# A change to a kernel

A Trainium2 kernel in raw Bass for eight cores. Each change is traced through the code before it is run; then its result is given, and at the end why.

## The inputs

From the reference program:

~~~python
D_MODEL = 1024
BATCH = 1
SEQ = 128
DEPTH = 1
DEC_BATCH = 1
DEC_SEQ = 2048
PAST_LEN = 256
GRID_W = 64
CHUNK = 128
D_A = 1024
H_A = 4
DH_A = D_A // H_A
D_B = 1024
G_B = 4
DG_B = D_B // G_B
N_IF = 2 * 2 * H_A
N_IN = 5 * D_A + N_IF + 3 * D_B + 2 * D_MODEL
EPS = 1e-6
kernel_name = "hybrid_mlstm_gmlp_diffusion_step"
_drawn_inputs = setup_inputs
def setup_inputs(seed: int = 0) -> dict:
    key = jax.random.key(seed)
    ks = jax.random.split(key, 20)
    nrm = lambda k, shape, s: jax.random.normal(k, shape, jnp.float32) * s
    f_bias = jnp.linspace(3.0, 6.0, H_A, dtype=jnp.float32)
    b_if = jnp.stack([nrm(ks[9], (DEPTH, 2, H_A), 0.1),
                      f_bias + nrm(ks[10], (DEPTH, 2, H_A), 0.1)], axis=2)
    return {
        "x_prompt": nrm(ks[0], (BATCH, SEQ, D_MODEL), 1.0),
        "x_sample": nrm(ks[1], (DEC_BATCH, DEC_SEQ, D_MODEL), 1.0),
        "c": nrm(ks[2], (DEC_BATCH, D_MODEL), 1.0),
        "state_C": nrm(ks[3], (DEC_BATCH, DEPTH, 2, H_A, DH_A, DH_A), 0.5),
        "state_n": nrm(ks[4], (DEC_BATCH, DEPTH, 2, H_A, DH_A), 0.5),
        "state_m": nrm(ks[5], (DEC_BATCH, DEPTH, 2, H_A), 1.0),
        "c_ctx": nrm(ks[6], (D_MODEL,), 1.0),
        "norm_g": 1.0 + nrm(ks[7], (DEPTH, D_MODEL), 0.02),
        "w_ada": nrm(ks[8], (DEPTH, D_MODEL, 3 * D_MODEL), 0.5 * D_MODEL ** -0.5),
        "b_ada": nrm(ks[11], (DEPTH, 3 * D_MODEL), 0.02),
        "w_in": nrm(ks[12], (DEPTH, D_MODEL, N_IN), D_MODEL ** -0.5),
        "b_if": b_if,
        "g_sgu": 1.0 + nrm(ks[13], (DEPTH, D_B), 0.02),
        "w_s": nrm(ks[14], (DEPTH, G_B, CHUNK, CHUNK), CHUNK ** -0.5),
        "b_s": 1.0 + nrm(ks[15], (DEPTH, G_B, CHUNK), 0.1),
        "w_proj_a": nrm(ks[16], (DEPTH, D_A, D_MODEL), D_A ** -0.5),
        "w_proj_b": nrm(ks[17], (DEPTH, D_B, D_MODEL), D_B ** -0.5),
        "w_out": nrm(ks[18], (DEPTH, D_MODEL, D_MODEL), D_MODEL ** -0.5),
        "norm_f": 1.0 + nrm(ks[19], (D_MODEL,), 0.02),
    }
def setup_inputs(seed=0):
    import zlib
    import numpy as np
    out = dict(_drawn_inputs(seed))
    spreads = {}
    factors = {'state_C': 8.0,
     'state_n': 4.378,
     'state_m': 6.591,
     'g_sgu': 8.0,
     'b_s': 4.942,
     'norm_f': 2.84}
    for name, (base, spread) in spreads.items():
        noise = np.random.default_rng([zlib.crc32(name.encode()), seed]).standard_normal(out[name].shape)
        drawn = base * np.exp(spread * noise) if base else spread * noise
        out[name] = __import__('jax').numpy.asarray(drawn.astype(out[name].dtype))
    for name, factor in factors.items():
        out[name] = (out[name] * factor).astype(out[name].dtype)
    return out
~~~

## The kernel

This version passes the check below. Parts that the changes do not touch are left out, as marked.

~~~python
from contextlib import ExitStack
import numpy as np
import concourse.bass as bass
from concourse import mybir
F32 = mybir.dt.float32
F32R = mybir.dt.float32r
ALU = mybir.AluOpType
ACT = mybir.ActivationFunctionType
AX = mybir.AxisListType
CORES = 8
P = 128
D = 1024
KT = D // P
H = 4
DH = D // H
DV = DH + 2
DE = DH + 1
HT = DH // P
N_IF = 4 * H
LAT = 16
OWNC = LAT // CORES
OWN = OWNC * P
CTXO = P // CORES
TOK = CTXO + OWN
REM = LAT - OWNC
NCH = 1 + OWNC + REM
HO = TOK + P
NU = 2 + REM // 2
PAIRS = KT // 2
PER_PAIR = 4
MOD_UNITS = PAIRS * PER_PAIR
# ... lines 32 to 39 left out
MOD_LATE = 12
UNIT = 1024
# ... lines 42 to 44 left out
        self.kind, self.j, self.g, self.units, self.i, self.p = kind, j, g, units, i, i % 2
def make_steps():
    steps, unit = [], 0
# ... lines 48 to 54 stand in the diff
        units = list(range(unit, unit + n))
        unit += n
# ... lines 57 to 59 left out
STEPS, UNITS = make_steps()
FIRST = {}
for _s in STEPS:
    FIRST.setdefault(_s.kind, _s.i)
GROUPS = REM // 2
LATE = FIRST["vb"]
LAST_KV = LATE - 1
# ... lines 67 to 75 left out
def spills_before(slot, n):
    return sum(m < n and at == slot for m, (_, at) in SPILL.items())
# ... lines 78 to 97 stand in the diff
                  ("rolemask", 2 * REM * H), ("cmask", 2 * CTXO), ("cupto", 2 * CTXO), ("pair_if", N_IF), ("b_if", N_IF), ("m0", 2 * H),
                  ("g_sgu", KT), ("norm_f", KT)):
    CONST[_name] = (_at, _at + _n)
    _at += _n
N_CONST = _at
N_FIRST = CONST["norm_g"][1]
def build(nc):
    def given(name, shape):
        return nc.dram_tensor(name, shape, F32, kind="ExternalInput").ap()
    def result(name, shape):
# ... lines 108 to 114 stand in the diff
    x_rem = given("x_rem", [REM, P, KT, P])
    c_cols = given("c_cols", [P, KT, 2])
    consts = given("consts", [P, N_CONST])
# ... lines 118 to 122 left out
    state0 = given("state0", [H, P, 2, HT, DE])
    y_out = result("y_out", [P, KT, TOK])
# ... lines 125 to 131 stand in the diff
        return top.enter_context(nc.semaphore(name))
    def sb(stack, name, shape, dt=F32):
        return stack.enter_context(nc.sbuf_tensor(name, shape, dt))
    with top:
        def same_place(stack, *tensors):
            made = []
            for name, shape, dt in tensors[:-1]:
                with nc.sbuf_tensor(name, shape, dt) as t:
# ... lines 140 to 143 left out
        cst = sb(top, "cst", [P, N_CONST])
        hown_raw, hown = zip(*(raw_and_part(top, f"hown{r}", [P, KT, HO]) for r in range(2)))
# ... lines 146 to 159 stand in the diff
        X = sb(top, "X", [P, 2, NCH, H])
        EX = sb(top, "EX", [P, 2 * REM * H + 4 * H])
# ... lines 162 to 170 left out
        ident, ones, pair_if, sum_parts = (const(n) for n in ("ident", "ones", "pair_if", "sum_parts"))
# ... lines 172 to 175 left out
        b_ada, norm_g, g_sgu, norm_f = (const(n) for n in ("b_ada", "norm_g", "g_sgu", "norm_f"))
# ... lines 177 to 180 left out
        with ExitStack() as st:
            x0 = sb(st, "x0", [P, KT, TOK])[:, :, :]
# ... lines 183 to 186 left out
            wif = sb(st, "wif", [P, KT, N_IF])[:, :, :]
# ... lines 188 to 190 left out
            mod_a = sb(st, "mod_a", [P, MOD_LATE, UNIT])
        hrem_raw, hrem = zip(*(raw_and_part(early, f"hrem{r}", [P, REM, KT, P]) for r in range(2)))
# ... lines 193 to 199 stand in the diff
            stage = [t[:, :, :] for t in stage_t]
        with ExitStack() as st:
            GS = sb(st, "GS", [P, NCH, 2, 2, H])
            AB = sb(st, "AB", [P, 2, NCH, H])
            TM, SI, WD = (sb(st, n, [P, 2, REM, H])[:, :, :, :] for n in ("TM", "SI", "WD"))
            GS, AB = GS[:, :, :, :, :], AB[:, :, :, :]
        state = [sb(early, f"run_state{s}", [P, 2, HT, DE])[:, :, :, :] for s in range(2)]
# ... lines 207 to 212 stand in the diff
        vN = sb(late, "vN", [P, OWNC + 1, H, DE])
        qT = sb(late, "qT", [P, KT, TOK])
        Sh = [sb(late, f"Sh{s}", [P, 2, HT, DE]) for s in range(2)]
        gateA, yahi = raw_and_part(late, "yahi", [P, KT, TOK])
        yT, uz, yblo = same_place(late, ("yT", [P, KT, TOK], F32), ("uz", [P, KT, TOK], F32), ("yblo", [P, KT, TOK], F32R))
        mg_sum, mglo = raw_and_part(late, "mglo", [P, KT, TOK])
        ga_ring = [sb(late, f"ga_ring{s}", [P, 2, TOK]) for s in range(2)]
        haT, yalo = raw_and_part(late, "yalo", [P, KT, TOK])
        ybhi, mghi, vb = same_place(late, ("ybhi", [P, KT, TOK], F32R), ("mghi", [P, KT, TOK], F32R), ("vb", [P, OWNC + 1, D], F32))
# ... lines 222 to 230 left out
        qs = sb(late, "qs", [P, 2, HT, OWN])
# ... lines 232 to 243 left out
        cB = sb(late, "cB", [P, 2 * H, CTXO])
        cem = sb(late, "cem", [P, 2 * H, CTXO])
# ... lines 246 to 258 stand in the diff
        side2 = top.enter_context(nc.psum_tensor("side2", [P, 512], F32))
# ... lines 260 to 274 stand in the diff
            sem(n) for n in ("sq_done", "tree_step", "tree_done", "ss_done", "ms_done", "pow_done", "diag_done", "bcast_done", "xhat_done",
                             "h32_done", "hhi_done", "h_ready", "half_made"))
        first_sq, first_tree, pair32, pair_hi, pair_ready = (sem(n) for n in ("first_sq", "first_tree", "pair32", "pair_hi", "pair_ready"))
        stage_act, stage_dve, rows_full, rows_copied, gates_done = (
            sem(n) for n in ("stage_act", "stage_dve", "rows_full", "rows_copied", "gates_done"))
        spilled = [sem(f"spilled{s}") for s in range(3)]
        chain, dve_step = sem("chain"), sem("dve_step")
        kv_done, kv_hi, kv_lo, own_done = sem("kv_done"), sem("kv_hi"), sem("kv_lo"), sem("own_done")
        s_loaded, s_init, s_made = [sem(f"s_loaded{s}") for s in range(2)], sem("s_init"), sem("s_made")
        s_stored = [sem(f"s_stored{s}") for s in range(2)]
        kT_made, v_made, vb_made = sem("kT_made"), sem("v_made"), sem("vb_made")
        late_loaded = {n: sem(f"late_{n}") for n in ("small", "q", "o", "u", "gb", "xown")}
# ... lines 287 to 308 left out
        def w_mod_at(m):
            return mod_a[:, m, :] if m < MOD_LATE else mod_b[:, m - MOD_LATE, :]
# ... lines 311 to 331 left out
        SQUARED_AT, SUMS_AT, ROOTS_AT, SCALED_AT, MODULATED_AT, HIGH_AT, LOW_AT, GATES_AT = ({s: [] for s in range(-1, len(STEPS))} for _ in range(8))
        STEP_OF = [0, 1] + [3 + (u - 2) * 9 // 4 for u in range(2, NU)]
# ... lines 334 to 338 left out
        MODULATED = [(1, 1), (2, 3), (4, 5), (6, 7), (8, 8)]
        HALVES = (range(KT // 2), range(KT // 2, KT))
        for n, (first, last) in enumerate(MODULATED):
            at = STEP_OF[last] + 3
            for half in range(2):
                MODULATED_AT[at + half].append((n, half))
            chunks = [-1] if n == 0 else list(range(2 * (first - 2), 2 * (last - 1)))
# ... lines 346 to 353 stand in the diff
        X_AT = {i: [] for i in range(len(STEPS))}
        for u in range(3, NU):
# ... lines 356 to 381 left out
        with nc.Block() as block:
            @block.sync
            def _(sp):
                def load(n):
                    if BEFORE[n] is not None:
                        sp.wait_ge(w_used, BEFORE[n] + 1)
# ... lines 388 to 394 stand in the diff
                    sp.dma_start(h_raw(1, u)[:, k, :, :], x_rem[2 * (u - 2) + k]).then_inc(x_loaded[2 + u % 2], 16)
                def spill(s):
                    if s.kind not in OUT_TO:
                        return
                    to, slot = SPILL[s.i - FIRST["q"]]
# ... lines 400 to 407 stand in the diff
                load_mod(2)
# ... lines 409 to 412 left out
                sp.dma_start(x1, x_ctx).then_inc(x_loaded[1], 16)
                load(3)
                sp.dma_start(cst[:, N_FIRST:], consts[:, N_FIRST:]).then_inc(more_const_loaded, 16)
# ... lines 416 to 419 left out
                sp.wait_ge(m_used, MOD_UNITS)
# ... lines 421 to 427 left out
                        load_x(u, k)
# ... lines 429 to 441 stand in the diff
                sp.wait_ge(y_stored, 16 * KT // 2)
            @block.gpsimd
            def _(pool):
# ... lines 445 to 447 left out
                nc.gpsimd.memset(csil[:, :, :], 0.0).then_inc(c_zero, 1)
# ... lines 449 to 465 left out
                def power(u):
                    pool.wait_ge(ms_done, u + 1)
                    if u:
                        nc.gpsimd.tensor_tensor(roots(u), roots(u), neghalf[:, 0:1].broadcast_to([P, len(token_tiles(u))]), ALU.pow).then_inc(pow_done, 1)
                        return
                    for t, (lo, hi) in enumerate(token_tiles(u)):
                        w = hi - lo
# ... lines 473 to 480 stand in the diff
                def load_state(h):
# ... lines 482 to 495 left out
                pool.wait_ge(w_used, STEPS[LAST_KV].units[-1] + 1)
# ... lines 497 to 501 left out
                def after(step):
                    pool.wait_ge(w_used, STEPS[LATE + step].units[-1] + 1)
                small = late_loaded["small"]
                for place, source in ((sel_raw[:, :, :], select), (wsT[:, :, :], ws_t), (wsC[:, :, :], ws_ctx), (trim[:, :, :], tri)):
# ... lines 506 to 526 stand in the diff
                    pool.dma_start(ga_ring[s][:, :, :], own_d[3][:, 2 * s:2 * s + 2, :]).then_inc(ga_loaded[s], 16)
# ... lines 528 to 533 left out
                pool.dma_start(xown[:, :, :], x_own).then_inc(late_loaded["xown"], 16)
# ... lines 535 to 562 left out
            def _(act):
# ... lines 564 to 630 left out
                def hook(name, arg):
                    if name == "scores":
                        h = arg
                        for d in range(2):
                            act.wait_ge(g_made, 2 * h + d + 1)
                            nc.scalar.activation(sc[:, d, :], Gb[:, d, :], ACT.Exp, bias=MS[:, d * H + h:d * H + h + 1],
                                                 scale=-1.0).then_inc(sc_made, 1)
                        for d in range(2):
                            act.wait_ge(arg_made, 2 * h + d + 1)
                            cut = P if d else 2 * P
                            for c, (lo, hi) in enumerate(((0, cut), (cut, 3 * P))):
                                last = nc.scalar.activation(pr[:, d, lo:hi], pr[:, d, lo:hi], ACT.Exp, bias=X[:, d, 1 + c, h:h + 1])
                            last.then_inc(e_made, 1)
                    elif name == "cscores":
                        act.wait_ge(carg_made, 1)
                        nc.scalar.activation(cP[:, :, :], cP[:, :, :], ACT.Exp).then_inc(ce_made, 1)
                    elif name == "mix" and arg == KT - 1:
                        act.wait_ge(yb32, KT)
                        nc.scalar.activation(ybhi[:, :, :], uz[:, :, :], ACT.Copy).then_inc(yb_hi, 1)
                def high_ya(n):
                    lo, hi = YA_TILES[n]
                    act.wait_ge(ya32, n + 1)
                    nc.scalar.activation(yahi[:, lo:hi, :], haT[:, lo:hi, :], ACT.Copy).then_inc(ya_hi, 1)
                def hooks(i):
                    for name, arg in HOOKS.get(i - 1, []):
# ... lines 656 to 661 stand in the diff
                act.wait_ge(wif_loaded, 16)
                nc.scalar.activation(few_if[0], wif, ACT.Copy).then_inc(wif_hi, 1)
# ... lines 664 to 712 left out
            def _(pe):
                uses = [0] * 4
                def take(b):
                    if uses[b]:
                        pe.wait_ge(side_read[b], uses[b])
                    elif b < 2:
                        pe.wait_ge(s_made, H * GROUPS)
                    elif b == 2:
                        pe.wait_ge(xhat_done, NU)
                    else:
                        pe.wait_ge(chain, 20)
                    uses[b] += 1
                    return side[b]
                def full(inst, b):
# ... lines 727 to 733 stand in the diff
                    for k in range(4):
# ... lines 735 to 756 left out
                def block_products(s, between):
# ... lines 758 to 776 left out
                    elif s.kind in ("v", "vb"):
                        for c in range(OWNC + 1):
                            lo = CTXO + c * P
                            out = b[:, c // 2, (c % 2) * DH:(c % 2 + 1) * DH]
                            for uu, n in enumerate(s.units):
                                pe.wait_ge(w_split, n + 1)
                                for k in range(4):
                                    K = 4 * uu + k
                                    for q, (l, r) in enumerate(PASSES):
                                        last = nc.tensor.matmul(out, hown[l][:, K, lo:lo + P], w_part(r, n)[:, k * DH:(k + 1) * DH],
# ... lines 787 to 792 stand in the diff
                        if s.kind == "pb" and s.j == 0:
# ... lines 794 to 797 left out
                        for uu, n in enumerate(s.units):
# ... lines 799 to 802 left out
                            for f in range(2):
                                for k in range(4):
                                    K = 4 * uu + k
# ... lines 806 to 837 left out
                    last.then_inc(bcast_done, 1)
# ... lines 839 to 863 stand in the diff
                    n = s.j * GROUPS + s.g
                    if n == 0:
                        pe.wait_ge(xhat_done, NU)
                        pe.wait_ge(rows_copied, len(GROUPED))
# ... lines 868 to 877 left out
                def hook(name, arg):
# ... lines 879 to 944 left out
                    elif name == "cheads":
                        pe.wait_ge(cps_made, 1)
                        out = take(3)
                        for k in range(KT):
# ... lines 949 to 954 stand in the diff
                            last = nc.tensor.transpose(out[:, a * P:(a + 1) * P], kT[:, HT * arg + a, OWN:NK], ident)
                        full(last, 3)
                    elif name == "cstate":
                        pe.wait_ge(kec_made, 2 * arg + 2)
# ... lines 959 to 1057 left out
            def _(dve):
                uses = [0] * 4
                chained = 0
                def then(inst):
                    nonlocal chained
                    chained += 1
                    inst.then_inc(dve_step, 1)
                    dve.wait_ge(dve_step, chained)
# ... lines 1066 to 1068 left out
                def filled(b):
                    uses[b] += 1
                    dve.wait_ge(side_full[b], uses[b])
                    return side[b]
# ... lines 1073 to 1130 left out
                def low_pair(j):
                    two = slice(2 * j, 2 * j + 2)
                    dve.wait_ge(pair_hi, j + 1)
                    nc.vector.tensor_tensor(hown[1][:, two, 0:TOK], hown_raw[1][:, two, 0:TOK], hown[0][:, two, 0:TOK].bitcast(F32),
# ... lines 1135 to 1140 stand in the diff
                    two = slice(2 * s.j, 2 * s.j + 2)
                    if s.kind in ("z", "zb"):
                        n = s.i - FIRST["q"]
                        dve.wait_ge(z_sig, sum(t.kind in ("z", "zb") for t in FIRST_PART[:n + 1]))
                        dve.wait_ge(*block_read(STEPS[s.i - 1]))
# ... lines 1146 to 1274 left out
                def own_maxima():
# ... lines 1276 to 1280 left out
                    for d in range(2):
                        to, of = CM[:, d, :], rows[0:H, d * OWN:(d + 1) * OWN]
                        if d:
                            to, of = to[:, ::-1], of[:, ::-1]
                        last = nc.vector.tensor_tensor_scan(to, zrow[:, :], of, LOWEST, ALU.add, ALU.max)
# ... lines 1286 to 1292 stand in the diff
                        nc.vector.tensor_tensor(cB[:, d * H:(d + 1) * H, :], LF[:, d, 0, :].unsqueeze(2).broadcast_to([P, H, CTXO]),
                                                cupto[:, d, :].unsqueeze(1).broadcast_to([P, H, CTXO]), ALU.mult)
# ... lines 1295 to 1298 left out
                def own_stabilisers():
                    cols = filled(3)[:, 0:2 * OWNC * H].rearrange("p (d c h) -> p d c h", d=2, h=H)
                    for d in range(2):
# ... lines 1302 to 1311 stand in the diff
                    got = filled(3)
                    flat = cem[:, :, :].rearrange("p d t -> p (d t)")
                    then(nc.vector.tensor_copy(cG[:, :, :].rearrange("p d t -> p (d t)"), got[:, 0:P]))
                    nc.vector.tensor_tensor(flat, cG[:, :, :].rearrange("p d t -> p (d t)"), got[:, P:2 * P], ALU.add).then_inc(cem_arg, 1)
                    dve.wait_ge(cem_arg, 1)
                    dve.sem_inc(side_read[3], 1)
# ... lines 1318 to 1326 left out
                def hook(name, arg):
# ... lines 1328 to 1402 left out
                    elif name == "cden":
# ... lines 1404 to 1408 left out
                        nc.vector.tensor_tensor(flat, flat, got, ALU.max).then_inc(side_read[3], 1)
                        dve.wait_ge(side_read[3], uses[3])
                        then(nc.vector.reciprocal(flat, flat))
                        then(nc.vector.tensor_tensor(cP[:, :, :], cP[:, :, :], cden[:, :, :], ALU.mult))
                        nc.vector.tensor_tensor(cps[:, :, :], cP[:, 0:H, :], cP[:, H:2 * H, :], ALU.add).then_inc(cps_made, 1)
                    elif name == "cheads":
# ... lines 1415 to 1420 stand in the diff
                            nc.vector.tensor_scalar(kec[:, d, :], got[:, 0:DH], EXc[:, d * H + arg:d * H + arg + 1], None,
                                                    ALU.mult).then_inc(kec_made, 1)
                        dve.wait_ge(kec_made, 2 * arg + 2)
                        dve.sem_inc(side_read[3], 1)
                    elif name == "cstate":
                        for b in range(4):
                            nc.vector.tensor_copy(Sh[arg % 2][:, b // 2, b % 2, :], filled(b)[:, 0:DE]).then_inc(side_read[b], 1)
# ... lines 1428 to 1448 stand in the diff
                    dve.wait_ge(ya_hi, n + 1)
                    nc.vector.tensor_tensor(yalo[:, lo:hi, :], haT[:, lo:hi, :], yahi[:, lo:hi, :].bitcast(F32), ALU.subtract).then_inc(ya_made, 1)
                then(nc.vector.memset(rdiag0[:, 0:P - 2 * N_IF], 0.0))
# ... lines 1452 to 1459 stand in the diff
                take_rows(0)
# ... lines 1461 to 1464 left out
                take_rows(1)
# ... lines 1466 to 1472 stand in the diff
                split(0)
# ... lines 1474 to 1482 left out
                for s in STEPS:
# ... lines 1484 to 1490 left out
                    for n in GATES_AT[i - 1] if i else []:
                        w = GROUPED[n][1] * P
# ... lines 1493 to 1499 stand in the diff
                        chain_sums()
# ... lines 1501 to 1506 left out
                    if i == LATE + 2:
                        own_maxima()
                        dve.wait_ge(late_loaded["small"], 16 * 5)
                        nc.vector.tensor_copy(sel[:, :, :], sel_raw[:, :, :]).then_inc(cm_parts, 1)
                    if i == LATE + 3:
# ... lines 1512 to 1518 stand in the diff
                        for c in range(OWNC):
# ... lines 1520 to 1527 left out
                    for k, n in enumerate(ahead(s)):
                        split(n)
# ... lines 1530 to 1546 stand in the diff
                    last = nc.vector.tensor_scalar(vss[0:hi - lo, 0, t:t + 1], side[Y_BANKS[t]][0:hi - lo, 0:1], 1.0 / D, EPS, ALU.mult, ALU.add)
# ... lines 1548 to 1558 left out
def tiles(w, lo, n):
    return w[:, lo:lo + n].reshape(KT, P, n).transpose(1, 0, 2)
# ... lines 1561 to 1563 left out
    at = lo + (np.array(order)[:, None] * DH + np.arange(DH)).ravel()
    return np.take(w, at, axis=axis)
# ... lines 1566 to 1575 left out
            t = np.concatenate([tiles(mine["kT"], s.j * DH, DH), tiles(mine["v"], s.j * DH, DH)], axis=2)
# ... lines 1577 to 1583 left out
def lay_mod(w_ada):
    out = np.empty((MOD_UNITS, P, UNIT), np.float32)
    for j in range(PAIRS):
        t = np.concatenate([tiles(w_ada, j * DH, DH), tiles(w_ada, D + j * DH, DH)], axis=2)
        for uu in range(PER_PAIR):
            half, e = uu % 2, uu // 2
# ... lines 1590 to 1596 stand in the diff
    return cols[:, order]
# ... lines 1598 to 1602 left out
    before = np.arange(REM) < core * OWNC
# ... lines 1604 to 1632 left out
    st = np.concatenate([sC, f(state_n)[0, 0][..., None]], axis=3).reshape(2, H, HT, P, DE)
# ... lines 1634 to 1636 left out
    in_maps, units = [], {}
    for core in range(CORES):
        order = head_order(core)
# ... lines 1640 to 1669 left out
~~~

## The check

Each version is built for the chip and then run in the instruction-level simulator with its race detector on. The run must end, and the outputs must be finite and agree with the reference within bounds. A version can fail by a data race, a semaphore race, a deadlock, NaN or inf, wrong values, a read of memory that it has not written, or a refusal by the build. The simulator fills memory that was never written with NaN and refuses most reads of bytes that still belong to an earlier tile.

## Change 1, to the kernel above

~~~diff
--- before.py
+++ after.py
@@ -48,7 +48,8 @@
     order = [("q", j) for j in range(4)]
     order += [(k, j) for j in range(4) for k in ("o", "z")] + [(k, j) for j in range(4) for k in ("u", "zb")]
     order += [(k, j) for k in ("ga", "gb") for j in range(4)] + [("kv", h) for h in range(H)]
-    order += [("vb", j) for j in range(4)] + [(k, j) for j in range(4) for k in ("kT", "v")]
+    order += [("vb", j) for j in range(4)]
+    order += [("kT", 0), ("v", 0), ("kT", 1), ("v", 1), ("kT", 2), ("kT", 3), ("v", 2), ("v", 3)]
     order += [(k, j) for k in ("pb", "pa", "out") for j in range(4)]
     for kind, j in order:
         n = 4 if kind == "kv" else 2
@@ -78,20 +79,19 @@
 def staged_before(n, by_act):
     return sum((s.kind in BY_ACT) == by_act for s in FIRST_PART[:n])
 HOOKS = {i: [] for i in range(len(STEPS) + 1)}
+MID = {LATE + 5: [("mix", k) for k in range(4)]}
 for _at, _name, _arg in [
-        (5, "scores", 0), (6, "mix", 0), (6, "mix", 1), (6, "mix", 2), (6, "mix", 3), (6, "heads", 0),
-        (7, "mix", 4), (7, "mix", 5), (7, "mix", 6), (7, "mix", 7), (7, "turn", 0), (7, "scores", 1), (8, "heads", 1),
-        (9, "turn", 1), (9, "scores", 2), (10, "heads", 2), (11, "turn", 2), (11, "cscores", 0), (11, "scores", 3),
-        (12, "heads", 3), (13, "cden", 0), (13, "turn", 3), (14, "cheads", 0), (15, "ckeys", 0), (16, "cstate", 0)]:
+        (5, "mix", 4), (5, "mix", 5), (5, "mix", 6), (5, "mix", 7), (6, "scores", 0), (7, "heads", 0), (8, "turn", 0), (8, "scores", 1), (9, "heads", 1),
+        (10, "turn", 1), (10, "scores", 2), (10, "cscores", 0), (11, "heads", 2), (12, "turn", 2), (12, "scores", 3), (12, "cden", 0),
+        (13, "heads", 3), (14, "turn", 3), (14, "cheads", 0), (15, "ckeys", 0), (16, "cstate", 0)]:
     HOOKS[LATE + _at].append((_name, _arg))
+HOOKS[LAST_KV - 2].append(("gate_half", 0))
+HOOKS[LAST_KV - 1].append(("gate_half", 1))
+HOOKS[LAST_KV].append(("gate_turn", 0))
 Y_TILES = ((0, P), (P, 2 * P), (2 * P, TOK))
 Y_BANKS = (2, 0, 1)
 YA_AFTER = (("cheads", 0),)
 YA_TILES = ((0, 8),)
-GATE_DOTS = {1: [0, 1], 2: [2], 3: [3, 4], 4: [5, 6], 5: [7]}
-LATE_UNIT = STEPS[LATE].units[0]
-GATE_LOADS = {LATE_UNIT + 4: [0, 1], LATE_UNIT + 5: [2, 3], LATE_UNIT + 9: [4], LATE_UNIT + 10: [5], LATE_UNIT + 11: [6], LATE_UNIT + 12: [7]}
-GATE_BUFS = 4
 CONST = {}
 _at = 0
 for _name, _n in (("ident", P), ("ones", P), ("sum_parts", 2), ("b_ada", 3 * KT), ("norm_g", KT), ("upto", 2 * P), ("role", 2 * REM * H),
@@ -108,7 +108,7 @@
         return nc.dram_tensor(name, shape, F32, kind="ExternalOutput").ap()
     w_units = given("w_units", [UNITS, P, UNIT])
     w_mod = given("w_mod", [MOD_UNITS, P, UNIT])
-    w_gate = given("w_gate", [KT, P, D])
+    w_gate = given("w_gate", [4, P, 2 * UNIT])
     w_if = given("w_if", [P, KT, N_IF])
     x_own = given("x_own", [P, KT, TOK])
     x_ctx = given("x_ctx", [P, KT, P])
@@ -125,7 +125,6 @@
     state_out = result("state_out", [P, 2, HT, DE])
     m_out = result("m_out", [1, 2 * H])
     own_d = nc.dram_tensor("own_d", [len(OUT_TO), P, KT, TOK], F32, kind="Internal").ap()
-    csil_d = nc.dram_tensor("csil_d", [P, KT, 2], F32, kind="Internal").ap()
     state_d = nc.dram_tensor("state_d", [H, P, 2, HT, DE], F32, kind="Internal").ap()
     top = ExitStack()
     def sem(name):
@@ -146,14 +145,16 @@
         whi = sb(top, "whi", [P, RING - 1, UNIT], F32R)
         wraw, wlo = raw_and_part(top, "wlo", [P, RING - 1, UNIT])
         cT, csig = (sb(top, n, [P, KT, 2]) for n in ("cT", "csig"))
+        csil = sb(top, "csil", [P, KT, 32])
         C0 = KT * 2 * N_IF
         few = sb(top, "few", [P, C0 - 2 * N_IF + P], F32R)
         few_if = [few[:, 0:C0].rearrange("p (k r n) -> p k r n", k=KT, r=2)[:, :, r, :] for r in range(2)]
+        wif_wide = sb(top, "wif_wide", [P, KT, 2 * N_IF])
         modT = sb(top, "modT", [P, 3 * KT, 2])
         modA = sb(top, "modA", [P, KT, 2])
         rcol = sb(top, "rcol", [P, 4 + 3])
         neghalf = sb(top, "neghalf", [P, 1])
-        with nc.sbuf_tensor("if_rows", [2 * N_IF, 4 * P], F32) as if_rows:
+        with nc.sbuf_tensor("if_rows", [P, 4 * P], F32) as if_rows:
             pass
         LF = sb(top, "LF", [P, 2, NCH, H])
         BT = sb(top, "BT", [P, 2, 2, NCH, H])
@@ -193,7 +194,7 @@
         SLOTS = 3
         with ExitStack() as st:
             rdiag = sb(st, "rdiag", [P, 2, 2 * P])
-            csil = sb(st, "csil", [P, KT, 32])
+            sb(st, "after_rdiag", [P, KT, 32])
             whi_end = sb(st, "whi_end", [P, UNIT], F32R)
             wraw_end, wlo_end = raw_and_part(st, "wlo_end", [P, UNIT])
             stage_t = [sb(st, f"stage{s}", [P, 2, TOK]) for s in range(3)]
@@ -207,6 +208,8 @@
         kslot = [[sb(early, f"kslot{s}{r}", [P, DH], F32R)[:, :] for r in range(2)] for s in range(SLOTS)]
         vslot = [[sb(early, f"vslot{s}{r}", [P, DV], F32R)[:, :] for r in range(2)] for s in range(SLOTS)]
         early.close()
+        gate_w = [hrem_raw[1 - e][:, 2 * half:2 * half + 2, :, :].rearrange("p c k t -> p (c k t)") for half in range(2) for e in range(2)]
+        gate_rows = hrem_raw[0][:, 4, :, :].rearrange("p k t -> p (k t)")
         late = ExitStack()
         NK = OWN + P
         kT = sb(late, "kT", [P, KT, NK])
@@ -246,13 +249,10 @@
         cden = sb(late, "cden", [P, 2 * H, CTXO])
         cps = sb(late, "cps", [P, H, CTXO])
         yacc = sb(late, "yacc", [P, 2, TOK])
-        zrow = sb(late, "zrow", [H, OWN])
         kec = Gb
+        zrow = qs[0:H, 0, 0, :]
         mixt = yacc[:, 1, :]
         xown = qT
-        gate_w = [t[:, :, :].rearrange("p k t -> p (k t)")[:, b * D:(b + 1) * D] for t in (yT, mg_sum) for b in range(2)]
-        csil_rows = haT[:, :, :].rearrange("p k t -> p (k t)")[:, 0:2 * D].rearrange("p (f j) -> p f j", j=2)
-        products = kT[:, 5:, :].rearrange("p k t -> p (k t)")[:, 0:D]
         late.close()
         blk = [top.enter_context(nc.psum_tensor(f"blk{p}", [P, 2, 512], F32)) for p in range(2)]
         side01 = top.enter_context(nc.psum_tensor("side01", [P, 2, 512], F32))
@@ -260,15 +260,14 @@
         side3 = top.enter_context(nc.psum_tensor("side3", [P, 512], F32))
         side = [side01[:, 0, :], side01[:, 1, :], side2[:, :], side3[:, :]]
         w_loaded = [sem(f"w_loaded{s}") for s in range(RING)]
-        m_loaded = [sem(f"m_loaded{n}") for n in range(MOD_LATE // 2 + MOD_UNITS - MOD_LATE)]
+        m_loaded = [sem(f"m_loaded{n}") for n in range(MOD_UNITS)]
         m_used = sem("m_used")
         w_hi, w_split, w_used = sem("w_hi"), sem("w_split"), sem("w_used")
         side_full = [sem(f"side_full{b}") for b in range(4)]
         side_read = [sem(f"side_read{b}") for b in range(4)]
         const_loaded, more_const_loaded, c_loaded, wif_loaded = sem("const_loaded"), sem("more_const_loaded"), sem("c_loaded"), sem("wif_loaded")
         c_sig, c_zero, c_silu, wif_hi, wif_split = (sem(n) for n in ("c_sig", "c_zero", "c_silu", "wif_hi", "wif_split"))
-        csil_stored, csil_loaded, gate_dots = sem("csil_stored"), sem("csil_loaded"), sem("gate_dots")
-        gate_loaded = [sem(f"gate_loaded{b}") for b in range(GATE_BUFS)]
+        gate_loaded, gate_rows_made = [sem(f"gate_loaded{q}") for q in range(4)], sem("gate_rows_made")
         rows_taken, mod_turned, mod_made = sem("rows_taken"), sem("mod_turned"), sem("mod_made")
         x_loaded = [sem(f"x_loaded{u}") for u in range(4)]
         sq_done, tree_step, tree_done, ss_done, ms_done, pow_done, diag_done, bcast_done, xhat_done, h32_done, hhi_done, h_ready, half_made = (
@@ -346,8 +345,9 @@
             for k, c in enumerate(chunks):
                 HIGH_AT[at + 2 + k // 2].append((n, c))
                 LOW_AT[at + 3 + k // 2].append(c)
-            GATES_AT[at + 4 + (len(chunks) - 1) // 2].append(n)
-            GATES_END = at + 4 + (len(chunks) - 1) // 2 + 1
+            gates_at = at + 2 if n else at + 4
+            GATES_AT[gates_at].append(n)
+            GATES_END = gates_at + 1
         GROUPED = [(0, 3, 1)] + [(3 + at, min(4, REM - at), 1 + min(at + 4, REM)) for at in range(0, REM, 4)]
         CH = GATES_END + 1
         assert CH + 3 <= FIRST["kv"]
@@ -388,7 +388,7 @@
                     sp.dma_start(w_raw(n), w_units[n]).then_inc(w_loaded[SLOT[n]], 16)
                 def load_mod(j):
                     for m in range(PER_PAIR * j, PER_PAIR * (j + 1)):
-                        sp.dma_start(w_mod_at(m), w_mod[m]).then_inc(m_loaded[m // 2 if m < MOD_LATE else m - MOD_LATE // 2], 16)
+                        sp.dma_start(w_mod_at(m), w_mod[m]).then_inc(m_loaded[m], 16)
                 def load_x(u, k):
                     if u >= 4 and k == 0:
                         sp.wait_ge(sq_done, u - 2)
@@ -400,8 +400,6 @@
                     sp.wait_ge(*block_read(s))
                     sp.dma_start(own_d[to][:, 2 * s.j:2 * s.j + 2, :], stage[slot]).then_inc(spilled[slot], 16)
                 sp.dma_start(cT[:, :, :], c_cols).then_inc(c_loaded, 16)
-                sp.dma_start(x0, x_own).then_inc(x_loaded[0], 16)
-                sp.dma_start(cst[:, 0:N_FIRST], consts[:, 0:N_FIRST]).then_inc(const_loaded, 16)
                 load_mod(0)
                 load_mod(1)
                 sp.dma_start(wif, w_if).then_inc(wif_loaded, 16)
@@ -429,13 +427,10 @@
                 spill(STEPS[FIRST["kv"] - 1])
                 for n in range(KV_UNITS + RING - 1, UNITS):
                     load(n)
-                    if n == LATE_UNIT + 4:
-                        sp.wait_ge(csil_stored, 16)
-                        sp.dma_start(csil_rows, csil_d.rearrange("p k j -> (p k) j").unsqueeze(0).broadcast_to([P, D, 2])).then_inc(csil_loaded, 16)
-                    for k in GATE_LOADS.get(n, []):
-                        if k >= GATE_BUFS:
-                            sp.wait_ge(gate_dots, k - GATE_BUFS + 1)
-                        sp.dma_start(gate_w[k % GATE_BUFS], w_gate[k]).then_inc(gate_loaded[k % GATE_BUFS], 16)
+                    if n == STEPS[LATE].units[0]:
+                        for q in range(4):
+                            sp.wait_ge(kv_done, (H - 1) * (GROUPS - 1) + q // 2 + 1)
+                            sp.dma_start(gate_w[q], w_gate[q]).then_inc(gate_loaded[q], 16)
                 for f in range(0, KT, 2):
                     sp.wait_ge(y_scaled, f // 2 + 1)
                     sp.dma_start(y_out[:, f:f + 2, :], yT[:, f:f + 2, :]).then_inc(y_stored, 16)
@@ -473,8 +468,6 @@
                         last = nc.gpsimd.tensor_tensor(roots(u)[0:w, t:t + 1], roots(u)[0:w, t:t + 1], neghalf[0:w, 0:1], ALU.pow)
                     last.then_inc(pow_done, 1)
                 power(0)
-                pool.wait_ge(c_silu, 1)
-                pool.dma_start(csil_d, csig[:, :, :]).then_inc(csil_stored, 16)
                 for u in range(1, NU):
                     tree(u)
                     power(u)
@@ -506,21 +499,19 @@
                     pool.dma_start(place, source).then_inc(small, 16)
                 after(0)
                 pool.dma_start(bsr[:, :, :], b_s).then_inc(small, 16)
+                pool.dma_start(uz[:, :, :], own_d[2]).then_inc(late_loaded["u"], 16)
                 after(1)
                 pool.dma_start(qT[:, :, :], own_d[0]).then_inc(late_loaded["q"], 16)
                 after(2)
                 pool.dma_start(Sh[0][:, :, :, :], state_d[0]).then_inc(sh_loaded[0], 16)
                 after(3)
                 pool.dma_start(Sh[1][:, :, :, :], state_d[1]).then_inc(sh_loaded[1], 16)
-                after(4)
-                pool.dma_start(gateA[:, :, :], own_d[1]).then_inc(late_loaded["o"], 16)
                 pool.wait_ge(vms_done, 1)
                 nc.gpsimd.tensor_tensor(vss[:, 1, :], vss[:, 1, :], neghalf[:, 0:1].broadcast_to([P, OWNC + 1]),
                                         ALU.pow).then_inc(vpow_done, 1)
-                pool.wait_ge(gate_dots, 6)
-                pool.dma_start(uz[:, :, :], own_d[2]).then_inc(late_loaded["u"], 16)
+                after(5)
+                pool.dma_start(gateA[:, :, :], own_d[1]).then_inc(late_loaded["o"], 16)
                 after(7)
-                pool.wait_ge(gate_dots, KT)
                 pool.dma_start(mg_sum[:, :, :], own_d[4]).then_inc(late_loaded["gb"], 16)
                 after(8)
                 for s in range(2):
@@ -656,6 +647,8 @@
                         hook(name, arg)
                         if (name, arg) in YA_AFTER:
                             high_ya(YA_AFTER.index((name, arg)))
+                act.dma_start(x0, x_own).then_inc(x_loaded[0], 16)
+                act.dma_start(cst[:, 0:N_FIRST], consts[:, 0:N_FIRST]).then_inc(const_loaded, 16)
                 act.wait_ge(c_loaded, 16)
                 nc.scalar.activation(csig[:, :, :], cT[:, :, :], ACT.Sigmoid).then_inc(c_sig, 1)
                 square(0)
@@ -727,7 +720,7 @@
                     inst.then_inc(side_full[b], 1)
                 def mod_products(m):
                     j, uu = m // PER_PAIR, m % PER_PAIR
-                    pe.wait_ge(m_loaded[m // 2 if m < MOD_LATE else m - MOD_LATE // 2], 32 if m < MOD_LATE else 16)
+                    pe.wait_ge(m_loaded[m], 16)
                     if uu == 0 and j >= 2:
                         pe.wait_ge(rows_taken, j - 1)
                     half, cols = uu % 2, slice((uu // 2) * DH, (uu // 2 + 1) * DH)
@@ -787,6 +780,9 @@
                                                                 start=(K == 0 and q == 0), stop=(K == KT - 1 and q == 2))
                                 if c == OWNC:
                                     last.then_inc(w_used, 1)
+                            if c == 0:
+                                for name, arg in MID.get(s.i, []):
+                                    hook(name, arg)
                     else:
                         src, lo, hi = {"kT": (hown, CTXO, HO), "pb": ((ybhi, yblo), 0, TOK), "pa": ((yahi, yalo), 0, TOK),
                                        "out": ((mghi, mglo), 0, TOK)}.get(s.kind, (hown, 0, TOK))
@@ -839,25 +835,31 @@
                 def gates(n):
                     first, chunks, units = GROUPED[n]
                     w = chunks * P
-                    pe.wait_ge(h_ready, units)
                     if n == 0:
+                        pe.wait_ge(h_ready, units)
                         pe.wait_ge(wif_split, 1)
                         pe.wait_ge(mod_made, PAIRS)
-                    else:
-                        pe.wait_ge(rows_copied, n)
+                        for K in range(KT):
+                            at = 2 * N_IF * K
+                            for r in (1, 0):
+                                last = nc.tensor.matmul(side[1][:, 0:w], few[:, at:at + P], hown[r][:, K, CTXO:HO],
+                                                        start=(K == 0 and r == 1), stop=(K == KT - 1 and r == 0))
+                        last.then_inc(rows_full, 1)
+                        return
+                    pe.wait_ge(rows_copied, n)
+                    pe.wait_ge(h32_done, 2 * (n + 1))
                     for K in range(KT):
-                        at = 2 * N_IF * K
-                        for r in (1, 0):
-                            src = hown[r][:, K, CTXO:HO] if n == 0 else hrem[r][:, first - 3:first - 3 + chunks, K, :]
-                            last = nc.tensor.matmul(side[1][:, 0:w], few[:, at:at + P], src,
-                                                    start=(K == 0 and r == 1), stop=(K == KT - 1 and r == 0))
+                        q = 32 * (K % 4)
+                        last = nc.tensor.matmul(side[1][q:q + 32, 0:w], wif_wide[:, K, :], hrem_raw[1][:, first - 3:first - 3 + chunks, K, :],
+                                                start=(K < 4), stop=(K >= 4), tile_position=(0, q))
                     last.then_inc(rows_full, 1)
                 def turn_gates(n):
                     first, chunks, _ = GROUPED[n]
                     pe.wait_ge(rows_copied, n + 1)
                     for k in range(chunks):
                         c = (1, 2, 0)[k] if n == 0 else first + k
-                        last = nc.tensor.matmul(side[3][:, c * N_IF:(c + 1) * N_IF], if_rows[:, k * P:(k + 1) * P], pair_if[0:2 * N_IF, :],
+                        parts = P if n else 2 * N_IF
+                        last = nc.tensor.matmul(side[3][:, c * N_IF:(c + 1) * N_IF], if_rows[0:parts, k * P:(k + 1) * P], pair_if[0:parts, :],
                                                 start=True, stop=True)
                     last.then_inc(gates_done, 1)
                 def own_state(s):
@@ -949,6 +951,22 @@
                             last = nc.tensor.matmul(out[:, k * CTXO:(k + 1) * CTXO], vN[:, OWNC, k // HT, (k % HT) * P:(k % HT + 1) * P],
                                                     cps[:, k // HT, :], start=True, stop=True)
                         full(last, 3)
+                    elif name == "gate_half":
+                        for e in range(2):
+                            out = side[2 + e] if arg else take(2 + e)
+                            pe.wait_ge(gate_loaded[2 * arg + e], 16)
+                            for k in range(4):
+                                q = 32 * k
+                                last = nc.tensor.matmul(out[q:q + 32, 0:512], csil[:, 4 * arg + k, :], gate_w[2 * arg + e][:, k * 512:(k + 1) * 512],
+                                                        start=(arg == 0), stop=(arg == 1), tile_position=(0, q))
+                            if arg:
+                                full(last, 2 + e)
+                    elif name == "gate_turn":
+                        pe.wait_ge(gate_rows_made, 2)
+                        out = take(2)
+                        for n in range(KT):
+                            last = nc.tensor.matmul(out[:, 2 * n:2 * n + 2], gate_rows[:, n * P:(n + 1) * P], sum_parts, start=True, stop=True)
+                        full(last, 2)
                     elif name == "ckeys":
                         out = take(3)
                         for a in range(HT):
@@ -1135,6 +1153,8 @@
                                             ALU.subtract).then_inc(pair_ready, 1)
                 def low(c):
                     dve.wait_ge(hhi_done, c + 2)
+                    if c >= 0:
+                        dve.wait_ge(rows_full, c // 4 + 2)
                     nc.vector.tensor_tensor(chunk_part(1, c), chunk_raw(1, c), chunk_part(0, c).bitcast(F32), ALU.subtract).then_inc(h_ready, 1)
                 def evacuate(s):
                     b = blk[s.p]
@@ -1286,7 +1306,7 @@
                     last.then_inc(side_read[3], 1)
                     then(nc.vector.memset(CMs_raw[:, :, :], 0.0))
                     then(nc.vector.tensor_copy(CMs[:, :, :], CMs_raw[:, :, :]))
-                    dve.wait_ge(side_read[3], 1)
+                    dve.wait_ge(side_read[3], uses[3])
                     then(nc.vector.tensor_copy(CMs[0:H, :, :], CM))
                     nc.vector.tensor_tensor(CMs[32:SROWS, :, :], CM, CMs[0:H, :, :].bitcast(F32), ALU.subtract)
                     for d in range(2):
@@ -1302,10 +1322,10 @@
                         last = nc.vector.tensor_tensor(em[:, d, :, :], cols[:, d, :, :],
                                                        MS[:, d * H:(d + 1) * H].unsqueeze(1).broadcast_to([P, OWNC, H]), ALU.max)
                     last.then_inc(side_read[3], 1)
-                    dve.wait_ge(side_read[3], 2)
+                    dve.wait_ge(side_read[3], uses[3])
                     nc.vector.tensor_tensor(em[:, :, :, :], em[:, :, :, :], BT[:, 0, :, 1:1 + OWNC, :], ALU.add).then_inc(em_arg, 1)
                     nc.vector.tensor_reduce(cgm[:, 0:1], filled(2)[:, 0:P], AX.X, ALU.max).then_inc(side_read[2], 1)
-                    dve.wait_ge(side_read[2], 1)
+                    dve.wait_ge(side_read[2], uses[2])
                     then(nc.vector.tensor_scalar(cgm[:, 0:1], cgm[:, 0:1], 0.0, None, ALU.max))
                     nc.vector.tensor_scalar(cdiag[:, :], ident, cgm[:, 0:1], None, ALU.mult).then_inc(cg_made, 1)
                 def context_stabilisers():
@@ -1415,6 +1435,18 @@
                         nc.vector.tensor_tensor(haT[:, :, 0:CTXO], filled(3)[:, 0:KT * CTXO].rearrange("p (k t) -> p k t", k=KT),
                                                 gateA[:, :, 0:CTXO], ALU.mult).then_inc(side_read[3], 1)
                         dve.wait_ge(side_read[3], uses[3])
+                    elif name == "gate_half":
+                        for e in range(2 if arg else 0):
+                            nc.vector.tensor_copy(gate_rows[:, e * 512:(e + 1) * 512], filled(2 + e)).then_inc(gate_rows_made, 1)
+                        if arg:
+                            dve.wait_ge(gate_rows_made, 2)
+                            dve.sem_inc(side_read[2], 1)
+                            dve.sem_inc(side_read[3], 1)
+                    elif name == "gate_turn":
+                        parts = filled(2)[:, 0:2 * KT].rearrange("p (k j) -> p k j", j=2)
+                        nc.vector.tensor_tensor(modT[:, 2 * KT:, :], parts, b_ada[:, 2 * KT:].unsqueeze(2).broadcast_to([P, KT, 2]),
+                                                ALU.add).then_inc(side_read[2], 1)
+                        dve.wait_ge(side_read[2], uses[2])
                     elif name == "ckeys":
                         got = filled(3)
                         for d in range(2):
@@ -1428,21 +1460,6 @@
                         for b in range(4):
                             dve.wait_ge(side_read[b], uses[b])
                         dve.sem_inc(cst_copied, 1)
-                def gate_dot(k):
-                    dve.wait_ge(csil_loaded, 16)
-                    dve.wait_ge(gate_loaded[k % GATE_BUFS], 16 * (k // GATE_BUFS + 1))
-                    col = 2 * KT + k
-                    if k:
-                        dve.wait_ge(gate_dots, k)
-                    for j in range(2):
-                        last = nc.vector.scalar_tensor_tensor(out=gate_w[k % GATE_BUFS] if j else products, in0=gate_w[k % GATE_BUFS], scalar=1.0, in1=csil_rows[:, :, j],
-                                                              op0=ALU.mult, op1=ALU.mult, accum_out=modT[:, col, j:j + 1])
-                    last.then_inc(gate_dots, 1)
-                    if k == KT - 1:
-                        dve.wait_ge(gate_dots, KT)
-                        nc.vector.tensor_tensor(modT[:, 2 * KT:, :], modT[:, 2 * KT:, :], b_ada[:, 2 * KT:].unsqueeze(2).broadcast_to([P, KT, 2]),
-                                                ALU.add).then_inc(gate_dots, 1)
-                        dve.wait_ge(gate_dots, KT + 1)
                 def low_ya(n):
                     lo, hi = YA_TILES[n]
                     dve.sem_inc(ya32, 1)
@@ -1452,8 +1469,7 @@
                 nc.vector.tensor_copy(few[:, C0:], rdiag0[:, 0:P - 2 * N_IF])
                 dve.wait_ge(c_sig, 1)
                 dve.wait_ge(c_zero, 1)
-                then(nc.vector.tensor_tensor(csig[:, :, :], cT[:, :, :], csig[:, :, :], ALU.mult))
-                nc.vector.tensor_copy(csil[:, :, 0:2], csig[:, :, :]).then_inc(c_silu, 1)
+                nc.vector.tensor_tensor(csil[:, :, 0:2], cT[:, :, :], csig[:, :, :], ALU.mult).then_inc(c_silu, 1)
                 first_squares()
                 dve.wait_ge(const_loaded, 16)
                 mean_square(0)
@@ -1466,7 +1482,9 @@
                 low_pair(0)
                 make_mod(1)
                 modulate_pair(1)
+                then(nc.vector.memset(wif_wide[:, :, :], 0.0))
                 dve.wait_ge(wif_hi, 1)
+                nc.vector.tensor_copy(wif_wide[:, :, 0:N_IF], wif)
                 nc.vector.tensor_tensor(few_if[1], wif, few_if[0].bitcast(F32), ALU.subtract).then_inc(wif_split, 1)
                 low_pair(1)
                 take_rows(2)
@@ -1493,7 +1511,8 @@
                         dve.wait_ge(rows_full, n + 1)
                         if n:
                             dve.wait_ge(gates_done, n)
-                        nc.vector.tensor_copy(if_rows[:, 0:w], side[1][0:2 * N_IF, 0:w]).then_inc(rows_copied, 1)
+                        parts = P if n else 2 * N_IF
+                        nc.vector.tensor_copy(if_rows[0:parts, 0:w], side[1][0:parts, 0:w]).then_inc(rows_copied, 1)
                     if i == CH:
                         chain_gates()
                     if i == CH + 1:
@@ -1512,7 +1531,7 @@
                         own_stabilisers()
                     if i == LATE + 4:
                         context_stabilisers()
-                    if i == LATE + 6:
+                    if i == LATE + 5:
                         dve.wait_ge(vpow_done, 1)
                         dve.wait_ge(late_loaded["small"], 16 * 5)
                         nc.vector.tensor_scalar(wss[:, :, 0:CTXO], wsC[:, :, :], vss[:, 1, OWNC:OWNC + 1], None, ALU.mult)
@@ -1530,17 +1549,17 @@
                         if k == 0:
                             for u in ROOTS_AT[i]:
                                 diagonal(u)
-                    for k in GATE_DOTS.get(i - LATE, []):
-                        gate_dot(k)
                     for u in SCALED_AT[i]:
                         scale(u)
                     if i == FIRST["kv"]:
                         chain_slots()
                     for c in LOW_AT[i]:
                         low(c)
-                    if i == LATE + 5:
+                    if i == LATE + 4:
                         dve.wait_ge(vss_done, OWNC + 1)
                         nc.vector.tensor_scalar(vss[:, 1, :], vss[:, 0, :], 1.0 / D, EPS, ALU.mult, ALU.add).then_inc(vms_done, 1)
+                    for name, arg in MID.get(i, []):
+                        hook(name, arg)
                 evacuate(STEPS[-1])
                 dve.wait_ge(ycol, 1)
                 for t, (lo, hi) in enumerate(Y_TILES):
@@ -1590,7 +1609,8 @@
             out[PER_PAIR * j + uu] = t[:, 4 * half:4 * half + 4, e * DH:(e + 1) * DH].reshape(P, UNIT)
     return out
 def lay_gate(w_ada):
-    return np.ascontiguousarray(w_ada[:, 2 * D:].reshape(KT, P, KT, P).transpose(2, 3, 1, 0).reshape(KT, P, D))
+    halves = [tiles(w_ada, 2 * D + e * 512, 512) for e in range(2)]
+    return np.ascontiguousarray(np.stack([halves[e][:, 4 * k:4 * k + 4].reshape(P, 2 * UNIT) for k in range(2) for e in range(2)]))
 def mod_columns(cols):
     pairs = np.arange(KT).reshape(PAIRS, 2)
     order = [c for two in pairs for c in (*two, *(KT + two))] + list(range(2 * KT, 3 * KT))
~~~

### Trace

1. Hunks in order.
- Order: kT/v steps become kT0, v0, kT1, v1, kT2, kT3, v2, v3.
- HOOKS, MID: mix 0-3 move inside step LATE+5, most of the others are re-placed, and three gate hooks sit on the last kv steps.
- DRAM: `w_gate` is [4, P, 2048]; `csil_d` goes.
- SBUF: `csil` and `wif_wide` in top; `if_rows` on 128 partitions; `after_rdiag`; `gate_w`, `gate_rows` in `hrem_raw`; `zrow` in `qs`.
- Semaphores: `m_loaded` 10 to 16; `gate_loaded` is per quarter; `gate_rows_made` is new; three go.
- `GATES_AT` is earlier. SP: gate loads on `kv_done`. ACT: x0 and first constants. Pool: uz and gateA are re-placed.
- PE: gates in fp32 column tiles, MID hooks, gate_half, gate_turn. DVE: `low` waits on `rows_full`, `uses` replaces literals, vss and wss come one step earlier. Host: `lay_gate`.

2. Is `wif_wide` written before use? DVE runs memset with `then`, then, after `wif_hi`, `tensor_copy(wif_wide[:, :, 0:N_IF], wif)`, then the subtract incrementing `wif_split`. PE waits `wif_split` in gates(0), ahead of every gates(n>0). Columns 16-31 stay zero. Written in time.

3. Does gates(n) see the unsplit h? `MODULATED` entry n has two halves, so `h32_done` 2*(n+1) covers group n: n=1 waits 4 for chunks 0-3, n=4 waits 10 for chunks 12-13. `GROUPED` gives (3,4), (7,4), (11,4), (15,2), matching. `low` overwrites raw 1 only after `rows_full >= c//4+2`: chunk 0 waits 2, chunk 8 waits 4, chunk 13 waits 5. Those are exactly groups 1, 3 and 4.

4. Is there a cycle between that wait and PE? `STEP_OF` for units 3, 5, 7, 8 is 5, 9, 14, 16, so `at` is 8, 12, 17, 19. The gates stand at 10, 14, 19, 21; modulation is at `at` and `at+1`, and low parts start at `at+3`. Each wait points to an earlier step. `CH` becomes 23, and 26 <= 28.

5. Are the column tiles legal? Output is `side[1][q:q+32, 0:w]` with w up to 512 fp32, one bank, and lhsT has 32 columns. K=0..3 start one quadrant each and K=4..7 accumulate. By the Trainium skill's page on PSUM, `first_mm` clears only the quadrants written, so the four groups stand apart. All 128 rows are written before DVE copies them.

6. Is `pair_if[0:128]` right? The four quadrant rows must sum, so rows 32-127 need the repeated identity. The constant is [P, N_IF], but its host line is left out. That is open, with no printed line against it.

7. Does the wider `if_rows` hurt its neighbours? Its 2048 bytes lie under LF (544), BT (1088) and part of X. The byte range is unchanged, and partitions 0-31 already needed ordering. The printed chain runs from CH, after group 4 has been turned.

8. In `gates`, the PE wait for `h_ready` beyond the first is gone. Does kv still see the low parts? low(13) runs at DVE step 22. kv units, first needed at step 28, are split later on that in-order queue, and PE waits on `w_split`. Ordered through the split, provided the omitted kv branch waits as the others do.

9. Gate loads. `gate_w` covers chunks 0-1 (half 0) and 2-3 (half 1) of both hrem tensors. SP waits `3*6+q//2+1`, i.e. 19, 19, 20, 20. If `kv_done` rose seven times per head, 19 would fall inside head 2 and overwrite live chunks. The printed v branch puts `w_used` on the last product; a kv head doing so for group 6 leaves six `kv_done` increments, which makes 19 head 3 group 0. The kv line is left out; the factor `GROUPS - 1` agrees only with that reading.

10. Does SP reach the load? The first LATE unit is 56+16 = 72, and the loop starts at `KV_UNITS + RING - 1`. The spill before it places KV_UNITS at the kv start, so 72 is included with a modest ring.

11. Gate arithmetic. Host order is k outer, e inner, matching `gate_w[2*arg+e]`. Each quarter is [P, 4*512]. Half 0 starts quadrants in sides 2 and 3; half 1 accumulates with start false. `sum_parts` folds quadrants, and `out[:, 2n:2n+2]` is gate tile n. `csil` is now in top, so it lives this long, and its columns 2-31 come from the Pool memset.

12. Side counts. PE takes sides 2 and 3 once in half 0 and fills them once in half 1; DVE calls `filled` once each, then `sem_inc`. gate_turn makes side 2 count 2. The old literals 1 and 2 in own_maxima and own_stabilisers would now pass early, and they became `uses[...]`. The first take of side 3 waits `chain` 20; its last increment is not shown.

13. Can late loads hit `gate_rows`? With hrem first in the early region, chunk 4 of raw 0 is bytes 16384-20479. Late kT ends at 12288 and vN at 24624, so only vN lies there. v is evacuated on DVE after gate_turn, which DVE has consumed. The `small` loads after kv follow later tensors. Lines 497-501 on Pool are left out. `gate_w` reads end before the last kv step, and uz waits for `after(0)`.

14. `gate_rows` write: DVE waits `side_full`, behind head 3 group 2 on PE, whose matmuls complete in order. No old read remains.

15. New step order: heads 0 at +7 needs v0 (+5); heads 1 at +9 needs v1 (+7); heads 2 at +11 needs v2 (+10); heads 3 at +13 needs v3 (+11). The old heads 0 also had a gap of one. kT and v each keep ascending heads, so their counts hold. cscores +10 follows kT3 +9.

16. MID: step LATE+5 is v0, in the v branch. PE finishes c=0, then runs mix 0-3; the c=1 start cannot spoil a finished c=0. DVE makes wss in iteration +5 and runs MID at its end, depending on step +4 only; mix 4-7 follow in HOOKS on both. ACT acts only on mix 7. Pool's power now precedes `after(5)`, so it never waits for v0's `w_used`; that matters because PE holds it until mix is done.

17. vss at +4 needs ACT's sums of vb, complete after step +3. Pool then powers after `after(3)`. gateA is loaded after(5), before turn 0 at +8. uz is issued after(0), before mix.

18. `zrow = qs[0:H, 0, 0, :]` is [4, 256], starts at partition 0, and qs is first needed by scores at +6. Its zeroing line is left out, but the name is unchanged. SBUF grows by about 1 to 2 KiB; the total cannot be formed.

19. x0 from ACT signals `x_loaded[0]` as before; csil now comes straight from `cT*csig`, with `c_silu` on that write.

20. Weighing: no printed line produces a fault. The riskiest new access is the gate DMA into hrem during head 3, closed by `sp.wait_ge(kv_done, (H - 1) * (GROUPS - 1) + q // 2 + 1)`. The remaining doubts are unseen lines: pair_if's rows, `kv_done` and Pool 497-501. The forecast is a pass.

Verdict before the run: it passes the check (chance of passing: 72 in 100).

### Result

The version passed the check. It also gave the right result on a Trainium2 chip.

## Why change 1 passed

A near version failed with a data race:

~~~text
RaceCondition: Single-core race (core 0)
WRITE(whi_end) without proper synchronization with prior op READ(TM) which is DVE instruction #189, but this WRITE is only synchronized with DVE instructions through #177.
Prior Instruction I-6894 : DVE TensorScalarPtr out=[dt.float32@SI_set+56:[[112, 128], [4, 14]]] in=[dt.float32@cst_set+128:[[890, 128], [1, 14]], 0, dt.float32@TM_set+56:[[112, 128], [4, 14]]] op0=AluOpType.mult reverse0=False op1=AluOpType.add reverse1=False apply_transpose=False is_tensor_scalar_addr=False is_scalar_tensor_tensor=True is_tensor_tensor_scan=True negate_second_output=False 
[cut]
~~~

From that version to this one:

~~~diff
--- before.py
+++ after.py
@@ -195,4 +195,5 @@
         with ExitStack() as st:
             rdiag = sb(st, "rdiag", [P, 2, 2 * P])
+            sb(st, "after_rdiag", [P, KT, 32])
             whi_end = sb(st, "whi_end", [P, UNIT], F32R)
             wraw_end, wlo_end = raw_and_part(st, "wlo_end", [P, UNIT])
~~~

The fragile place is SBUF layout. Moving `csil` into `top` takes its `KT*32*4` = 1024 bytes per partition out of the stack that holds `rdiag`, so `whi_end` would slide down. The next stack has GS (1088 bytes), AB (544), then TM, SI and WD (448 each). The first `with ExitStack() as st` block closes before the second opens, and nothing is allocated between them, so both start at one base: TM covers 1632 to 2080 and WD ends at 2976.

`rdiag` takes 2048 bytes. Without a filler `whi_end` starts at 2048, on TM's tail. The near version's message names this pair: WRITE(whi_end) against DVE #189 reading TM, ordered only through #177. That read starts at element 56 with step 4 and count 14, so it reaches element 108, at bytes 2064 to 2067 from the base, inside `whi_end`.

`sb(st, "after_rdiag", [P, KT, 32])` puts the 1024 bytes back. `whi_end` starts at 3072, above WD, as it did in the kernel before the change, where `csil` stood there. Nothing needs to order the ring's last slot against the chain's temporaries.

The deciding rule comes from the message: an overlapping write must be ordered after the earlier read. The layout comes from the code. The chip run of the passing version gave the right result; no chip run of the near version is shown.

The trace in hindsight. The forecast was right, but the trace did not close the real risk. Step 1 lists `after_rdiag`, and no later step asks what it separates; step 20 calls the gate DMA into hrem the riskiest access. The near version broke at `whi_end` over TM instead.

Steps 3, 4, 10 and 13 recount correctly.

Step 6 (rows of `pair_if`), step 9 (`kv_done` per head), step 12 (last `chain` count), step 13 (Pool's hidden lines), step 17 and step 18 (the zeroing of `zrow`) rest partly on left-out lines. The pass shows that none of them breaks the checked run. It does not show how many times `kv_done` rises per head.

To carry over. When a buffer moves out of a stack whose bytes later tensors reuse, recompute the offsets of everything allocated after it, and check each new overlap for ordering or for a filler that keeps the old offsets.
